# A change to a kernel

A Trainium2 kernel in Tile for eight cores. Each change is traced through the code before it is run; then its result is given, and at the end why.

## The inputs

From the reference program:

~~~python
D_MODEL = 2048
BATCH = 1
SEQ = 256
DEPTH = 2
RMS_EPS = 1e-6
GLA_WIDTH = D_MODEL // 2
GLA_HEADS = 4
GLA_KEY_WIDTH = GLA_WIDTH // 2
GLA_DK = GLA_KEY_WIDTH // GLA_HEADS
GLA_DV = GLA_WIDTH // GLA_HEADS
GLA_GATE_RANK = 16
GLA_GATE_TAU = 16.0
GLA_CHUNK = 64
GLA_SPLITS = (GLA_KEY_WIDTH, GLA_KEY_WIDTH, GLA_WIDTH, GLA_WIDTH, GLA_GATE_RANK)
GLA_COLS = sum(GLA_SPLITS)
RWKV_WIDTH = D_MODEL - GLA_WIDTH
RWKV_HEAD = 64
RWKV_HEADS = RWKV_WIDTH // RWKV_HEAD
RWKV_DECAY_LORA = max(32, int(round(1.8 * RWKV_WIDTH ** 0.5 / 32)) * 32)
RWKV_AAA_LORA = max(32, int(round(1.8 * RWKV_WIDTH ** 0.5 / 32)) * 32)
RWKV_GATE_LORA = max(32, int(round(0.6 * RWKV_WIDTH ** 0.8 / 32)) * 32)
RWKV_SPLITS = (RWKV_WIDTH, RWKV_WIDTH, RWKV_WIDTH, RWKV_DECAY_LORA, RWKV_AAA_LORA, RWKV_GATE_LORA)
RWKV_COLS = sum(RWKV_SPLITS)
RWKV_LN_EPS = RWKV_HEAD * 1e-5
MIX_IN_COLS = GLA_COLS + RWKV_COLS
MOBA_HEADS = 16
MOBA_HD = D_MODEL // MOBA_HEADS
MOBA_BLOCK = 256
~~~

The reference program's inputs, by name, type and shape, before any split over the cores:

~~~text
x: bfloat16 [1, 256, 2048]
norm_mix: bfloat16 [2, 2048]
norm_ffn: bfloat16 [2, 2048]
norm_final: bfloat16 [2048]
mix_in_w: bfloat16 [1, 2048, 6448]
gla_gate_w2: bfloat16 [1, 16, 512]
gla_gate_b: bfloat16 [1, 512]
gla_norm: bfloat16 [1, 256]
rwkv_mu: bfloat16 [1, 3360]
rwkv_w0: bfloat16 [1, 1024]
rwkv_w2: bfloat16 [1, 64, 1024]
rwkv_a0: bfloat16 [1, 1024]
rwkv_a2: bfloat16 [1, 64, 1024]
rwkv_g2: bfloat16 [1, 160, 1024]
rwkv_k_k: bfloat16 [1, 1024]
rwkv_k_a: bfloat16 [1, 1024]
rwkv_r_k: bfloat16 [1, 16, 64]
rwkv_ln_w: bfloat16 [1, 1024]
rwkv_ln_b: bfloat16 [1, 1024]
mix_out_w: bfloat16 [1, 2048, 2048]
attn_qkv_w: bfloat16 [1, 2048, 6144]
attn_out_w: bfloat16 [1, 2048, 2048]
ffn_gate_w: bfloat16 [2, 2048, 5632]
ffn_up_w: bfloat16 [2, 2048, 5632]
ffn_down_w: bfloat16 [2, 5632, 2048]
~~~

## The kernel

This version passes the check below. Parts that the changes do not touch are left out, as marked.

~~~python
import math
import numpy as np
from concourse import mybir
import concourse.bass as bass
AX = ("core_a", "core_b", "hbm")
BF = mybir.dt.bfloat16
F32 = mybir.dt.float32
U16 = mybir.dt.uint16
I32 = mybir.dt.int32
ACT = mybir.ActivationFunctionType
OP = mybir.AluOpType
XY = mybir.AxisListType
PE = mybir.EngineType.PE
G8 = [list(range(8))]
KAPPA = -0.6065306597126334
K2 = 0.5 * KAPPA
SYNC = mybir.DependencyInfo(mybir.DependencyClass.Sync, mybir.DependencyReason.DATA)
NOSYNC = mybir.DependencyInfo(mybir.DependencyClass.NoSync, mybir.DependencyReason.DATA)
def input_shard_spec():
    col = (None, None, AX)
    return {
        "mix_in_w": col, "mix_out_w": col, "attn_out_w": col,
        "ffn_gate_w": col, "ffn_up_w": col, "ffn_down_w": (None, AX, None),
        "norm_ffn": (None, AX), "norm_final": (AX,),
        "rwkv_w0": (None, AX), "rwkv_a0": (None, AX), "rwkv_k_k": (None, AX), "rwkv_k_a": (None, AX),
        "rwkv_ln_w": (None, AX), "rwkv_ln_b": (None, AX), "rwkv_r_k": (None, AX, None),
        "rwkv_w2": col, "rwkv_a2": col, "rwkv_g2": col,
        "gla_gate_w2": (None, None, ("core_a", "core_b")), "gla_gate_b": (None, ("core_a", "core_b")),
        "gla_norm": (None, "hbm"),
    }
EARLY = ("dl", "twa", "sqk", "th", "km", "rn", "kn", "am", "E2", "fk", "sg")
MERGE = ("n2", "d20", "d21", "d30", "d31", "dl00", "dl01", "dl10", "dl11", "X00", "X01", "X10", "X11")
def const_tables():
# ... lines 34 to 38 left out
    def blk(b):
        return (i[:, None] // b == i[None, :] // b).astype(np.float32)
    lev = []
    for b in (8, 16, 32, 64):
# ... lines 43 to 49 left out
    D = (s - (t + 128)).astype(np.float32)
    M = np.where(D <= 0, 0.0, -1e30).astype(np.float32)
# ... lines 52 to 58 left out
def kernel(tc, ins, outs):
# ... lines 60 to 67 left out
    V, S, T, GP = nc.vector, nc.scalar, nc.tensor, nc.gpsimd
    dma = nc.sync.dma_start
    NCB = cb_np.shape[1]
    with tc.sbuf_pool(name="wp", bufs=1) as wp, tc.sbuf_pool(name="sb", bufs=1) as sb, \
            tc.sbuf_pool(name="mx0", bufs=1) as mx0, tc.sbuf_pool(name="mx1", bufs=1) as mx1, \
            tc.psum_pool(name="ps", bufs=1) as psp:
        half = [0]
        bump = {}
        def ov(h, region, shape, dt, name):
            n = int(np.prod(shape[1:])) * (4 if dt == F32 else 2)
            o = bump.get((h, region), 6688 if region == "m" else 0)
            bump[(h, region)] = o + (n + 31) // 32 * 32
            return (mx0, mx1)[h].tile(shape, dt, name=name, offset=o)
        later_tiles = {}
        def lt(h, shape, dt, name):
            if (h, name) not in later_tiles:
                later_tiles[(h, name)] = ov(h, "l", shape, dt, f"{name}_l{h}")
            return later_tiles[(h, name)]
        def pt(name, bank):
            return psp.tile([128, 512], F32, name=name, tag=f"{bank}_{half[0]}")
        def ptb(name, bank):
            return psp.tile([128, 8, 128], BF, name=name, tag=f"{bank}_{half[0]}")
        def mm(out, lhsT, rhs, start=True, stop=True):
            return T.matmul(out, lhsT, rhs, start=start, stop=stop)
        def rsqrt_mean(y, ss, n, eps, nm):
            t = sb.tile([128, 2], F32, name="nt_" + nm)
            V.tensor_scalar(t[:, 0:1], ss, 0.5 / n, 0.5 * eps, OP.mult, OP.add)
            V.tensor_scalar(y.bitcast(I32), t[:, 0:1].bitcast(I32), -0.5, 1597463007.0 - 2.0 ** 22, OP.mult, OP.add)
            for _ in range(2):
                V.scalar_tensor_tensor(t[:, 1:2], y, t[:, 0:1], y, OP.mult, OP.mult)
                V.scalar_tensor_tensor(y, t[:, 1:2], 1.5, y, OP.subtract, OP.mult)
        g2 = nc.gpsimd.dma_start
        idt = sb.tile([128, 128], BF, name="idt")
        pr0 = sb.tile([16, 128], BF, name="pr0")
        x_sb = [sb.tile([128, 2048], BF, name=f"x_sb{h}", tag=f"t1{h}") for h in range(2)]
        wm = wp.tile([128, 16, 806], BF, name="wm", tag="w_a")
        def ld_wm(c):
            dma(out=wm[:, 2 * c:2 * c + 2, :], in_=ins["mix_in_w"][0, c * 256:(c + 1) * 256, :].rearrange("(k p) c -> p k c", p=128))
        dma(out=x_sb[0][:], in_=ins["x"][0, 0:128, :])
# ... lines 107 to 111 left out
        pr = sb.tile([18, 128], BF, name="pr")
# ... lines 113 to 121 left out
        for c in range(2, 8):
            if c == 6:
                dma(out=x_sb[1][:], in_=ins["x"][0, 128:256, :])
            ld_wm(c)
        ident = idt[:]
        cb = sb.tile([128, NCB], BF, name="cb")
        dma(out=cb[:], in_=cb_d[:, :])
        lw2 = sb.tile([128, 5, 128], BF, name="lw2")
        V.memset(lw2[:], 0.0)
# ... lines 131 to 135 left out
        fb = sb.tile([128, 640], BF, name="fb")
# ... lines 137 to 140 left out
        def wdma(out, in_):
            i = dma(out=out, in_=in_)
            if len(flight) >= 3:
                tc.add_manual_dep(i.ins, flight[-3].ins.name, SYNC, reason="throttle")
            elif flight_gate:
                tc.add_manual_dep(i.ins, flight_gate[0].ins.name, SYNC, reason="gate")
            flight.append(i)
        flight_gate = []
        wmo = wp.tile([128, 16, 256], BF, name="wmo", tag="w_o")
        wg, wu, wd = [None, None], [None, None], [None, None]
        def load_mo():
            for c in range(4):
                wdma(wmo[:, 4 * c:4 * c + 4, :], ins["mix_out_w"][0, c * 512:(c + 1) * 512, :].rearrange("(k p) c -> p k c", p=128))
        def load_ffn(l):
            wg[l] = [wp.tile([128, 2, 704], BF, name=f"wg{l}{c}", tag=f"w_g{c}") for c in range(8)]
            wu[l] = [wp.tile([128, 2, 704], BF, name=f"wu{l}{c}", tag=f"w_u{c}") for c in range(8)]
            for c in range(8):
                wdma(wg[l][c][:], ins["ffn_gate_w"][l, c * 256:(c + 1) * 256, :].rearrange("(k p) c -> p k c", p=128))
                wdma(wu[l][c][:], ins["ffn_up_w"][l, c * 256:(c + 1) * 256, :].rearrange("(k p) c -> p k c", p=128))
            wd[l] = wp.tile([128, 6, 2048], BF, name=f"wd{l}", tag="w_a")
            for k in range(5):
                wdma(wd[l][:, k, :], ins["ffn_down_w"][l, k * 128:(k + 1) * 128, :])
            wdma(wd[l][0:64, 5, :], ins["ffn_down_w"][l, 640:704, :])
        half[0] = 0
        S.preload_act_table_set("exp_and_others")
        p0 = ptb("p0", "b")
        T.transpose(p0[:, 0, 0:16], pr0[:, :], ident[0:16, 0:16])
        pb0 = sb.tile([128, 16], BF, name="pb0")
        V.tensor_copy(pb0[:], p0[:, 0, 0:16])
        hres = [sb.tile([128, 2, 128], F32, name=f"hres{h}") for h in range(2)]
        Pgb = wp.tile([128, 2, 8, 806], BF, name="Pgb", tag="w_p")
        Pg = [Pgb[:, h, :, :] for h in range(2)]
        xgb = sb.tile([128, 2, 16, 128], BF, name="xgb", tag="t2")
        xgs, pps, sss = {}, {}, {}
        def x_tr(h, c):
            half[0] = h
            p = ptb(f"xt{h}{c}", f"c{c}")
            for k in range(8):
                T.transpose(p[:, k, :], x_sb[h][:, (8 * c + k) * 128:(8 * c + k + 1) * 128], ident)
            V.tensor_tensor(xgb[:, h, 8 * c:8 * c + 8, :], p[:], pb0[:, 8 * c:8 * c + 8].unsqueeze(2).to_broadcast([128, 8, 128]), OP.mult)
        def x_ss(h):
            ss = sss[h] = sb.tile([128, 2], F32, name=f"ssx{h}")
            sq = (mx0, mx1)[h].tile([128, 2048], BF, name=f"sqx{h}", offset=2048)
            S.activation(sq[:], x_sb[h][:], ACT.Square, accum_out=ss[:, 0:1])
            rsqrt_mean(ss[:, 1:2], ss[:, 0:1], 2048, 1e-6, f"x{h}")
            half[0] = h
            pps[h] = [pt(f"pp{h}{j}", "bg"[j]) for j in range(2)]
        def proj_k(h, k):
            for j in range(2):
                mm(pps[h][j][:, 0:403], xgb[:, h, k, :], wm[:, k, j * 403:(j + 1) * 403], k == 0, k == 15)
        def proj_send(h):
            ss, pp = sss[h], pps[h]
            po = (mx0, mx1)[h].tile([128, 806], BF, name=f"po{h}", offset=6144)
            S.activation(po[:, 0:403], pp[0][:, 0:403], ACT.Copy, scale=ss[:, 1:2])
            i = V.tensor_scalar(po[:, 403:806], pp[1][:, 0:403], ss[:, 1:2], None, OP.mult)
            if h == 0:
                flight_gate.append(i)
            with tc.collective(replica_groups=G8, shared_outs=[Pg[h]], sems=1, stream=f"s{h}") as cc:
                i = cc.remote_dma_broadcast_einops(Pg[h], po[:], remote_sem=cc.sems[0], repeat="R p f -> S p R f")
                cc.wait_inc(cc.sems[0], i, acquire=[Pg[h]])
        def own_x(h):
            half[0] = h
            p = ptb(f"xr{h}", "g")
            for c in range(2):
                T.transpose(p[:, c, :], x_sb[h][:, bass.ds(pid * 256 + c * 128, 128)], ident)
            S.copy(hres[h][:], p[:, 0:2, :])
        x_ss(0)
        x_ss(1)
        with tc.manual_schedule(engines={PE}):
            x_tr(0, 0)
            x_tr(0, 1)
# ... lines 212 to 222 left out
            for k in range(6, 14):
                proj_k(1, k)
            half[0] = 0
            psw = ptb("psw", "c0")
            T.transpose(psw[:, 0, 0:18], pr[:, :], ident[0:18, 0:18])
            for k in range(14, 16):
                proj_k(1, k)
            proj_send(1)
        load_mo()
        load_ffn(0)
        half[0] = 0
        pf = sb.tile([128, 28], F32, name="pf")
        V.tensor_copy(pf[:, 0:18], psw[:, 0, 0:18])
        V.tensor_scalar(pf[:, 18:20], pf[:, 11:13], 0.5, None, OP.mult)
        V.tensor_scalar(pf[:, 20:21], pf[:, 14:15], 0.5, None, OP.mult)
        V.tensor_scalar(pf[:, 21:22], pf[:, 14:15], -0.5, 1.0, OP.mult, OP.add)
        V.memset(pf[:, 22:23], 10.0 * math.log(2.0))
        V.memset(pf[:, 23:24], -K2)
        V.memset(pf[:, 24:25], K2)
        V.memset(pf[:, 25:26], -0.5)
        V.memset(pf[:, 26:27], 0.5)
        V.memset(pf[:, 27:28], 64e-5)
        gc16 = sb.tile([128, 2], F32, name="gc16")
        V.memset(gc16[:, 0:1], -1.0 / 16)
        V.memset(gc16[:, 1:2], 1.0 / 16)
        rkb = sb.tile([128, 2], BF, name="rkb")
        V.tensor_scalar(rkb[:], cb[:, C_HM:C_HM + 2], pf[:, 15:16], None, OP.mult)
        ones_t = sb.tile([128, 128], F32, name="ones_t")
        V.memset(ones_t[:], 1.0)
# ... lines 252 to 254 left out
        minc = cb[:, C_M4 + 128:C_M4 + 256].bitcast(U16)
        one_b = cb[:, C_ONE:C_ONE + 1]
        stA = {}
        trw = [sb.tile([128, 6, 132], BF, name=f"trw{h}") for h in range(2)]
        V.memset(trw[0][:, :, 0:1], 0.0)
        attm_ = [sb.tile([128, 128], BF, name=f"attm{h}") for h in range(2)]
        sc4_ = [[sb.tile([128, 4, 128], BF, name=f"sc4{h}{j}") for j in range(2)] for h in range(2)]
        nd1_ = [sb.tile([128, 2, 128], BF, name=f"nd1{h}") for h in range(2)]
        CS_ = [sb.tile([128, 129], F32, name=f"CS{h}") for h in range(2)]
# ... lines 264 to 269 left out
        lns, tanhs, pins, later = {}, {}, {}, []
        def mixer(h, oT):
            half[0] = h
            P = Pg[h].rearrange("p r f -> p (r f)")
            attm, sc4, nd1, CS = attm_[h], sc4_[h], nd1_[h], CS_[h]
            def w(shape, dt, nm):
                reg = "e" if nm in EARLY else "t" if nm in MERGE else "m"
                return ov(h, reg, shape, dt, f"{nm}_{h}")
            def after(pin, i):
                if h == 1:
                    tc.add_manual_dep(i.ins, pins[pin].ins.name, NOSYNC, reason="order")
            def tanh(out, in_, **kw):
                i = S.activation(out, in_, ACT.Tanh, **kw)
                if h == 1:
                    for l in lns[0]:
                        tc.add_manual_dep(i.ins, l.ins.name, NOSYNC, reason="act table")
                tanhs.setdefault(h, []).append(i)
            def ln(out, in_, **kw):
                i = S.activation(out, in_, ACT.Ln, **kw)
                tc.add_manual_dep(i.ins, lnset.ins.name, NOSYNC, reason="act table")
                lns.setdefault(h, []).append(i)
# ... lines 291 to 293 left out
            if h == 1:
                tc.add_manual_dep(i.ins, pins["sc0"].ins.name, NOSYNC, reason="order")
# ... lines 296 to 311 left out
            def shift(j):
                V.scalar_tensor_tensor(lr[:, j, :], dl[:, j, :], pf[:, 5 + j:6 + j], tr[:, j, 1:129], OP.mult, OP.add)
# ... lines 314 to 358 left out
            for t_ in tanhs[h]:
                tc.add_manual_dep(lnset.ins, t_.ins.name, NOSYNC, reason="act table")
# ... lines 361 to 409 left out
            def evac(j, dst, src):
                if h == 0 and j == 1:
                    V.tensor_copy(dst, src)
                else:
                    S.copy(dst, src)
# ... lines 415 to 421 left out
            def grow(name, j, d, parts, extra=None):
                p = pt(name, f"c{j}")
                v = p[:, 0:384].rearrange("p (a t) -> p a t", a=3)
                with tc.manual_schedule(engines={PE}):
                    mm(v[:, 0:2, :], ident, d, True, False)
                    for a_ in range(2):
                        mm(v[:, a_, :], parts[a_][0], parts[a_][1], False, a_ == 1)
                    if extra:
                        mm(v[:, 2, :], extra[0], extra[1])
                return v
# ... lines 432 to 478 left out
            BB = w([128, 128], F32, "BB")
            LG = w([128, 128], F32, "LG")
# ... lines 481 to 485 left out
            for l in range(4):
                for j in range(2):
# ... lines 488 to 490 left out
                    if h == 1 and l == 0:
                        tc.add_manual_dep(i.ins, pins["op0"].ins.name, NOSYNC, reason="order")
                    if h == 1 and l == 1:
                        later.append(i)
                    X = w([128, 128], BF, f"X{l % 2}{j}")
# ... lines 496 to 513 left out
            U = w([128, 128], BF, "U")
# ... lines 515 to 544 left out
            tc.add_manual_dep(i.ins, lnset.ins.name, NOSYNC, reason="act table")
# ... lines 546 to 549 left out
            if h == 0:
# ... lines 551 to 554 left out
                srw = sb.tile([128, 128], F32, name="srw")
# ... lines 556 to 595 left out
            if h == 0:
# ... lines 597 to 604 left out
                sgl = sb.tile([128, 256], F32, name="sgl")
# ... lines 606 to 608 left out
            for c in range(2):
                i = T.transpose(pot[:, c, :], oc[:, c, :], ident)
                tc.add_manual_dep(i.ins, lasty.ins.name, NOSYNC, reason="order")
            pins[f"oT{h}"] = S.copy(oT[:], pot[:, 0:2, :])
        bias = sb.tile([128, 2, 256], F32, name="bias")
        def make_bias():
            cf = lt(0, [128, 512], F32, "cf")
            slo = sb.tile([128, 2], F32, name="slo")
            g2(out=cf[:], in_=cf_d[:, 0:512])
            g2(out=slo[:], in_=sl_d[bass.ds(pid, 1), :].to_broadcast([128, 2]))
            g2(out=fb[:, 384:640], in_=ins["norm_final"][:].unsqueeze(0).to_broadcast([128, 256]))
            for j in range(2):
                i = V.scalar_tensor_tensor(bias[:, j, :], cf[:, 0:256], slo[:, j:j + 1], cf[:, 256:512], OP.mult, OP.add)
                tc.add_manual_dep(i.ins, pins["ff00"].ins.name, NOSYNC, reason="order")
        def gather(h, dst, src):
            with tc.collective(replica_groups=G8, shared_outs=[dst], sems=1, stream=f"s{h}") as cc:
                i = cc.remote_dma_broadcast_einops(dst, src, remote_sem=cc.sems[0], repeat="R p f -> S p R f")
                cc.wait_inc(cc.sems[0], i, acquire=[dst])
        def a2a(h, dst, src):
            with tc.collective(replica_groups=G8, shared_outs=[dst], sems=1, stream=f"s{h}") as cc:
                i = cc.remote_dma_broadcast_einops(dst, src, remote_sem=cc.sems[0], rearrange="R p S f -> S p R f")
                cc.wait_inc(cc.sems[0], i, acquire=[dst])
        oTt = [sb.tile([128, 2, 128], BF, name=f"oT{h}") for h in range(2)]
        oAllb = sb.tile([128, 2, 8, 256], BF, name="oAllb", tag="t2")
        oAll = [oAllb[:, h, :, :] for h in range(2)]
        pay = [sb.tile([128, 258], BF, name=f"pay{h}") for h in range(2)]
        hAll = [lt(h, [128, 8, 258], BF, "hAll") for h in range(2)]
        zrt = [sb.tile([128, 8, 256], BF, name=f"zr{h}", tag=f"t1{h}") for h in range(2)]
        zt_ = [lt(h, [128, 8, 256], BF, "zt") for h in range(2)]
        zt = [zt_[h][:] for h in range(2)]
        zr = [zrt[h][:] for h in range(2)]
        def hi_lo(h, ss):
            V.tensor_copy(pay[h][:, 256:257], ss)
            V.tensor_tensor(pay[h][:, 257:258], ss, pay[h][:, 256:257], OP.subtract)
        def send_h(h, gcol):
            half[0] = h
            sqh = lt(h, [128, 256], BF, "sqh")
            for c in range(2):
                V.tensor_scalar(pay[h][:, c * 128:(c + 1) * 128], hres[h][:, c, :], pf[:, gcol[c]:gcol[c] + 1], None, OP.mult)
            for c in range(2):
                S.activation(sqh[:, c * 128:(c + 1) * 128], hres[h][:, c, :], ACT.Square)
            pss = pt(f"pss{h}", "b")
            with tc.manual_schedule(engines={PE}):
                for c in range(2):
                    mm(pss[:, 0:1], sqh[:, c * 128:(c + 1) * 128], one_b, c == 0, c == 1)
            hi_lo(h, pss[:, 0:1])
            gather(h, hAll[h][:], pay[h][:])
        def out_proj(h, wo, mixer_order):
            half[0] = h
            gather(h, oAll[h], oTt[h][:].rearrange("p c t -> p (c t)"))
            for c in range(2):
                p = pt(f"pop{h}{c}", f"c{c}")
                n = 0
                with tc.manual_schedule(engines={PE}):
                    for R in range(8):
                        for cc_ in range(2):
                            kt_ = cc_ * 8 + R if mixer_order else 2 * R + cc_
                            pins[f"op{h}"] = mm(p[:, 0:128], wo[:, kt_, c * 128:(c + 1) * 128], oAll[h][:, R, cc_ * 128:(cc_ + 1) * 128], n == 0, n == 15)
                            n += 1
                V.tensor_tensor(hres[h][:, c, :], p[:, 0:128], hres[h][:, c, :], OP.add)
        def rstd(h):
            half[0] = h
            r = sb.tile([128, 4], F32, name=f"r{h}")
            V.reduce_sum(r[:, 0:1], hAll[h][:, :, 256:258], axis=XY.XY)
            rsqrt_mean(r[:, 1:2], r[:, 0:1], 2048, 1e-6, f"r{h}")
            return r
        def ffn(h, l):
            half[0] = h
            r = rstd(h)
            V.tensor_scalar(r[:, 2:3], r[:, 1:2], 0.5, None, OP.mult)
            V.tensor_tensor(r[:, 3:4], r[:, 2:3], r[:, 1:2], OP.mult)
            act = lt(h, [128, 704], BF, "act")
            sgt = lt(h, [128, 704], F32, "sgt")
            for j in range(2):
                pgt = pt(f"pgt{h}", ("c0", "b")[j])
                pup = pt(f"pup{h}", ("c1", "g")[j])
                js = slice(j * 352, (j + 1) * 352)
                with tc.manual_schedule(engines={PE}):
                    for k in range(16):
                        xT = hAll[h][:, k // 2, (k % 2) * 128:(k % 2) * 128 + 128]
                        i = mm(pgt[:, 0:352], xT, wg[l][k // 2][:, k % 2, js], k == 0, k == 15)
                        pins.setdefault(f"ff{h}{l}", i)
                        if h == 1 and j == 1 and k == 0:
                            tc.add_manual_dep(i.ins, pins[f"ph0{l}"].ins.name, NOSYNC, reason="order")
                        mm(pup[:, 0:352], xT, wu[l][k // 2][:, k % 2, js], k == 0, k == 15)
                S.activation(sgt[:, js], pgt[:, 0:352], ACT.Tanh, scale=r[:, 2:3])
                V.scalar_tensor_tensor(sgt[:, js], sgt[:, js], 1.0, pgt[:, 0:352], OP.add, OP.mult)
                V.scalar_tensor_tensor(act[:, js], pup[:, 0:352], r[:, 3:4], sgt[:, js], OP.mult, OP.mult)
            pat_ = ptb(f"pact{h}", "c0")
            aT = lt(h, [128, 6, 128], BF, "aT")
            for k in range(6):
                n = 128 if k < 5 else 64
                T.transpose(pat_[0:n, k, :], act[:, k * 128:k * 128 + n], ident)
            S.copy(aT[:, 0:5, :], pat_[:, 0:5, :])
            V.tensor_copy(aT[0:64, 5, :], pat_[0:64, 5, :])
            zv = zt[h].rearrange("p s f -> p (s f)")
            for q in range(4):
                p = pt(f"pdn{h}{q}", ("c1", "b", "g", "c1")[q])
                with tc.manual_schedule(engines={PE}):
                    for k in range(6):
                        n = 128 if k < 5 else 64
                        i = mm(p[:], aT[0:n, k, :], wd[l][0:n, k, q * 512:(q + 1) * 512], k == 0, k == 5)
                        if h == 0 and l == 0 and q == 0 and k == 0:
                            tc.add_manual_dep(i.ins, pins["op1"].ins.name, NOSYNC, reason="order")
                if q % 2 == 0:
                    S.copy(zv[:, q * 512:(q + 1) * 512], p[:])
                else:
                    V.tensor_copy(zv[:, q * 512:(q + 1) * 512], p[:])
            a2a(h, zr[h], zt[h])
            ph = pt(f"ph{h}", "c0")
            with tc.manual_schedule(engines={PE}):
                if l == 0:
                    for c in range(2):
                        for R in range(8):
                            pins[f"ph{h}{l}"] = mm(ph[:, c * 128:(c + 1) * 128], zr[h][:, R, c * 128:(c + 1) * 128], ident, R == 0, R == 7)
                else:
                    for R in range(8):
                        pins[f"ph{h}{l}"] = mm(ph[:, 0:256], ident, zr[h][:, R, :], R == 0, R == 7)
            return ph
        kT = sb.tile([128, 2, 256], BF, name="kT")
        vT = [sb.tile([128, 256], BF, name=f"vT{h}") for h in range(2)]
        def attn(h):
            half[0] = h
            r = rstd(h)
            pqk, pvv = pt(f"pqk{h}", "c0"), pt(f"pvv{h}", "c1")
            with tc.manual_schedule(engines={PE}):
                for k in range(16):
                    xT = hAll[h][:, k // 2, (k % 2) * 128:(k % 2) * 128 + 128]
                    i = mm(pqk[:], xT, wqkv[:, k, 0:2, :].rearrange("p a c -> p (a c)"), k == 0, k == 15)
                    if h == 0 and k == 14:
                        tc.add_manual_dep(i.ins, pins["ph10"].ins.name, NOSYNC, reason="order")
                    mm(pvv[:, 0:256], xT, wqkv[:, k, 2, :], k == 0, k == 15)
            qk = lt(h, [128, 512], BF, "qk")
            V.tensor_scalar(qk[:], pqk[:], r[:, 1:2], None, OP.mult)
            S.activation(vT[h][:], pvv[:, 0:256], ACT.Copy, scale=r[:, 1:2])
            pq = ptb(f"pqT{h}", "b")
            for j in range(4):
                T.transpose(pq[:, j, :], qk[:, j * 128:(j + 1) * 128], ident)
            qT = lt(h, [128, 2, 128], BF, "qT")
            S.copy(qT[:], pq[:, 0:2, :])
            V.tensor_copy(kT[:, :, h * 128:(h + 1) * 128], pq[:, 2:4, :])
            nk = 128 * (h + 1)
            pl = pt(f"pl{h}", "g")
            plv = pl[:].rearrange("p (j s) -> p j s", j=2)
            for j in range(2):
                mm(plv[:, j, 0:nk], qT[:, j, :], kT[:, j, 0:nk])
            lg = lt(h, [128, 2, 256], F32, "lg")
            V.scalar_tensor_tensor(lg[:, :, 0:nk], plv[:, :, 0:nk], 128 ** -0.5, bias[:, :, 256 - nk:256], OP.mult, OP.add)
            mx = lt(h, [128, 2], F32, "mx")
            V.reduce_max(mx[:], lg[:, :, 0:nk], axis=XY.X)
            V.tensor_scalar(mx[:], mx[:], -1.0, None, OP.mult)
            pe_ = lt(h, [128, 2, 256], BF, "pe_")
            sm = lt(h, [128, 2], F32, "sm")
            for j in range(2):
                S.activation(pe_[:, j, 0:nk], lg[:, j, 0:nk], ACT.Exp, bias=mx[:, j:j + 1], accum_out=sm[:, j:j + 1])
            V.reciprocal(sm[:], sm[:])
            dg = lt(h, [128, 2, 128], BF, "dg")
            for j in range(2):
                V.tensor_scalar(dg[:, j, :], ident, sm[:, j:j + 1], None, OP.mult)
            ppt = pt(f"ppt{h}", "b")[:].rearrange("p (a t) -> p a t", a=4)
            for j in range(2):
                for b in range(h + 1):
                    mm(ppt[:, j * 2 + b, :], pe_[:, j, b * 128:(b + 1) * 128], dg[:, j, :])
            pT = lt(h, [128, 4, 128], BF, "pT")
            if h == 1:
                V.tensor_copy(pT[:], ppt[:, 0:4, :])
            else:
                for j in range(2):
                    V.tensor_copy(pT[:, 2 * j, :], ppt[:, 2 * j, :])
            po = pt(f"poa{h}", "c0")
            with tc.manual_schedule(engines={PE}):
                for j in range(2):
                    for b in range(h + 1):
                        mm(po[:, j * 128:(j + 1) * 128], vT[b][:, j * 128:(j + 1) * 128], pT[:, j * 2 + b, :], b == 0, b == h)
            S.copy(oTt[h][:], po[:, 0:256].rearrange("p (c t) -> p c t", c=2))
        def add_res(h, ph):
            V.tensor_tensor(hres[h][:], ph[:, 0:256].rearrange("p (c t) -> p c t", c=2), hres[h][:], OP.add)
        def final(h, htok, ph):
            half[0] = h
            hf = lt(h, [128, 256], F32, "hf")
            V.tensor_tensor(hf[:], ph[:, 0:256], htok[:].rearrange("p c t -> p (c t)"), OP.add)
            sqf = lt(h, [128, 256], BF, "sqh")
            ssf = sb.tile([128, 1], F32, name=f"ssf{h}")
            S.activation(sqf[:], hf[:], ACT.Square, accum_out=ssf[:])
            V.tensor_tensor(pay[h][:, 0:256], hf[:], fb[:, 384:640], OP.mult)
            hi_lo(h, ssf[:])
            gather(h, hAll[h][:], pay[h][:])
            r = rstd(h)
            o = osb_
            S.activation(o[:, h, 0:1024].rearrange("p (r f) -> p r f", r=4), hAll[h][:, 0:4, 0:256], ACT.Copy, scale=r[:, 1:2])
            V.tensor_scalar(o[:, h, 1024:2048].rearrange("p (r f) -> p r f", r=4), hAll[h][:, 4:8, 0:256], r[:, 1:2], None, OP.mult)
            dma(out=outs[0][0, h * 128:(h + 1) * 128, 0:1024], in_=o[:, h, 0:1024])
            nc.scalar.dma_start(out=outs[0][0, h * 128:(h + 1) * 128, 1024:2048], in_=o[:, h, 1024:2048])
        def res_tok(h):
            half[0] = h
            idf_t = lt(h, [128, 128], F32, "idf")
            V.tensor_copy(idf_t[:], ident)
            idf = idf_t[:]
            p = pt(f"prt{h}", "g")
            hb = lt(h, [128, 2, 128], F32, "htok")
            for c in range(2):
                T.transpose(p[:, c * 128:(c + 1) * 128], hres[h][:, c, :], idf)
            V.tensor_copy(hb[:], p[:, 0:256].rearrange("p (c t) -> p c t", c=2))
            return hb
        for h in range(2):
            mixer(h, oTt[h])
            out_proj(h, wmo, True)
            send_h(h, (2, 3))
        wqkv = wp.tile([128, 16, 3, 256], BF, name="wqkv", tag="w_p")
        for c in range(4):
            for j in range(3):
                wdma(wqkv[:, 4 * c:4 * c + 4, j, :],
                     ins["attn_qkv_w"][0, c * 512:(c + 1) * 512, bass.ds(pid * 256 + j * 2048, 256)].rearrange("(k p) c -> p k c", p=128))
        wao = wp.tile([128, 16, 256], BF, name="wao", tag="w_o")
        for c in range(4):
            wdma(wao[:, 4 * c:4 * c + 4, :], ins["attn_out_w"][0, c * 512:(c + 1) * 512, :].rearrange("(k p) c -> p k c", p=128))
        for h in range(2):
            ph = ffn(h, 0)
            if h == 0:
                for i in later:
                    tc.add_manual_dep(i.ins, pins["ff00"].ins.name, NOSYNC, reason="order")
            add_res(h, ph)
            send_h(h, (0, 1))
        make_bias()
        load_ffn(1)
        for h in range(2):
            attn(h)
            out_proj(h, wao, False)
            send_h(h, (4, 17))
        osb_ = sb.tile([128, 2, 2048], BF, name="o_sb", tag="t2")
        for h in range(2):
            ht = res_tok(h)
            ph = ffn(h, 1)
            final(h, ht, ph)
~~~

## The check

Each version is built for the chip and then run in the instruction-level simulator with its race detector on. The run must end, and the outputs must be finite and agree with the reference within bounds. A version can fail by a data race, a semaphore race, a deadlock, NaN or inf, wrong values, a read of memory that it has not written, or a refusal by the build. The simulator fills memory that was never written with NaN and refuses most reads of bytes that still belong to an earlier tile. Tile gives a tile its slot at its first write; tiles of one tag take their slots in the order in which the code first writes them, while other ready work may be reordered; a deadlock over slots is found when the kernel is built.

## Change 1, to the kernel above

~~~diff
--- before.py
+++ after.py
@@ -11,6 +11,7 @@
 OP = mybir.AluOpType
 XY = mybir.AxisListType
 PE = mybir.EngineType.PE
+ORD = {PE, mybir.EngineType.DVE, mybir.EngineType.Activation}
 G8 = [list(range(8))]
 KAPPA = -0.6065306597126334
 K2 = 0.5 * KAPPA
@@ -151,12 +152,13 @@
         def load_mo():
             for c in range(4):
                 wdma(wmo[:, 4 * c:4 * c + 4, :], ins["mix_out_w"][0, c * 512:(c + 1) * 512, :].rearrange("(k p) c -> p k c", p=128))
-        def load_ffn(l):
+        def load_gu(l):
             wg[l] = [wp.tile([128, 2, 704], BF, name=f"wg{l}{c}", tag=f"w_g{c}") for c in range(8)]
             wu[l] = [wp.tile([128, 2, 704], BF, name=f"wu{l}{c}", tag=f"w_u{c}") for c in range(8)]
             for c in range(8):
                 wdma(wg[l][c][:], ins["ffn_gate_w"][l, c * 256:(c + 1) * 256, :].rearrange("(k p) c -> p k c", p=128))
                 wdma(wu[l][c][:], ins["ffn_up_w"][l, c * 256:(c + 1) * 256, :].rearrange("(k p) c -> p k c", p=128))
+        def load_dn(l):
             wd[l] = wp.tile([128, 6, 2048], BF, name=f"wd{l}", tag="w_a")
             for k in range(5):
                 wdma(wd[l][:, k, :], ins["ffn_down_w"][l, k * 128:(k + 1) * 128, :])
@@ -229,7 +231,8 @@
                 proj_k(1, k)
             proj_send(1)
         load_mo()
-        load_ffn(0)
+        load_gu(0)
+        load_dn(0)
         half[0] = 0
         pf = sb.tile([128, 28], F32, name="pf")
         V.tensor_copy(pf[:, 0:18], psw[:, 0, 0:18])
@@ -640,113 +643,140 @@
         def hi_lo(h, ss):
             V.tensor_copy(pay[h][:, 256:257], ss)
             V.tensor_tensor(pay[h][:, 257:258], ss, pay[h][:, 256:257], OP.subtract)
-        def send_h(h, gcol):
+        def gcols(stage):
+            return ((2, 3), (0, 1), (4, 17))[stage]
+        phs = {}
+        def sqs(h, stage):
             half[0] = h
             sqh = lt(h, [128, 256], BF, "sqh")
+            g = gcols(stage)
+            S.activation(sqh[:].rearrange("p (c t) -> p c t", c=2), hres[h][:], ACT.Square)
             for c in range(2):
-                V.tensor_scalar(pay[h][:, c * 128:(c + 1) * 128], hres[h][:, c, :], pf[:, gcol[c]:gcol[c] + 1], None, OP.mult)
+                V.tensor_scalar(pay[h][:, c * 128:(c + 1) * 128], hres[h][:, c, :], pf[:, g[c]:g[c] + 1], None, OP.mult)
+        def pss(h):
+            half[0] = h
+            sqh = lt(h, [128, 256], BF, "sqh")
+            p = pt(f"pss{h}", "b")
             for c in range(2):
-                S.activation(sqh[:, c * 128:(c + 1) * 128], hres[h][:, c, :], ACT.Square)
-            pss = pt(f"pss{h}", "b")
+                mm(p[:, 0:1], sqh[:, c * 128:(c + 1) * 128], one_b, c == 0, c == 1)
+            hi_lo(h, p[:, 0:1])
+            gather(h, hAll[h][:], pay[h][:])
+        def og(h):
+            gather(h, oAll[h], oTt[h][:].rearrange("p c t -> p (c t)"))
+        def op(h, wo, mixer_order):
+            half[0] = h
+            ps_ = [pt(f"pop{h}{c}", f"c{c}") for c in range(2)]
             with tc.manual_schedule(engines={PE}):
                 for c in range(2):
-                    mm(pss[:, 0:1], sqh[:, c * 128:(c + 1) * 128], one_b, c == 0, c == 1)
-            hi_lo(h, pss[:, 0:1])
-            gather(h, hAll[h][:], pay[h][:])
-        def out_proj(h, wo, mixer_order):
-            half[0] = h
-            gather(h, oAll[h], oTt[h][:].rearrange("p c t -> p (c t)"))
+                    for n in range(16):
+                        R, cc_ = n // 2, n % 2
+                        kt_ = cc_ * 8 + R if mixer_order else 2 * R + cc_
+                        pins[f"op{h}"] = mm(ps_[c][:, 0:128], wo[:, kt_, c * 128:(c + 1) * 128], oAll[h][:, R, cc_ * 128:(cc_ + 1) * 128], n == 0, n == 15)
             for c in range(2):
-                p = pt(f"pop{h}{c}", f"c{c}")
-                n = 0
-                with tc.manual_schedule(engines={PE}):
-                    for R in range(8):
-                        for cc_ in range(2):
-                            kt_ = cc_ * 8 + R if mixer_order else 2 * R + cc_
-                            pins[f"op{h}"] = mm(p[:, 0:128], wo[:, kt_, c * 128:(c + 1) * 128], oAll[h][:, R, cc_ * 128:(cc_ + 1) * 128], n == 0, n == 15)
-                            n += 1
-                V.tensor_tensor(hres[h][:, c, :], p[:, 0:128], hres[h][:, c, :], OP.add)
+                V.tensor_tensor(hres[h][:, c, :], ps_[c][:, 0:128], hres[h][:, c, :], OP.add)
         def rstd(h):
             half[0] = h
             r = sb.tile([128, 4], F32, name=f"r{h}")
             V.reduce_sum(r[:, 0:1], hAll[h][:, :, 256:258], axis=XY.XY)
             rsqrt_mean(r[:, 1:2], r[:, 0:1], 2048, 1e-6, f"r{h}")
             return r
-        def ffn(h, l):
-            half[0] = h
-            r = rstd(h)
-            V.tensor_scalar(r[:, 2:3], r[:, 1:2], 0.5, None, OP.mult)
-            V.tensor_tensor(r[:, 3:4], r[:, 2:3], r[:, 1:2], OP.mult)
+        fst, rs_ = {}, {}
+        def rst(h, f):
+            r = rs_[h] = rstd(h)
+            if f:
+                V.tensor_scalar(r[:, 2:3], r[:, 1:2], 0.5, None, OP.mult)
+                V.tensor_tensor(r[:, 3:4], r[:, 2:3], r[:, 1:2], OP.mult)
+        def gu(h, l, j, k0, k1):
+            half[0] = h
+            if k0 == 0:
+                fst[h] = (pt(f"pgt{h}", ("c0", "b")[j]), pt(f"pup{h}", ("c1", "g")[j]))
+            pgt, pup = fst[h]
+            js = slice(j * 352, (j + 1) * 352)
+            with tc.manual_schedule(engines={PE}):
+                for k in range(k0, k1):
+                    xT = hAll[h][:, k // 2, (k % 2) * 128:(k % 2) * 128 + 128]
+                    i = mm(pgt[:, 0:352], xT, wg[l][k // 2][:, k % 2, js], k == 0, k == 15)
+                    pins.setdefault(f"ff{h}{l}", i)
+                    mm(pup[:, 0:352], xT, wu[l][k // 2][:, k % 2, js], k == 0, k == 15)
+        def silu(h, j):
             act = lt(h, [128, 704], BF, "act")
             sgt = lt(h, [128, 704], F32, "sgt")
-            for j in range(2):
-                pgt = pt(f"pgt{h}", ("c0", "b")[j])
-                pup = pt(f"pup{h}", ("c1", "g")[j])
-                js = slice(j * 352, (j + 1) * 352)
-                with tc.manual_schedule(engines={PE}):
-                    for k in range(16):
-                        xT = hAll[h][:, k // 2, (k % 2) * 128:(k % 2) * 128 + 128]
-                        i = mm(pgt[:, 0:352], xT, wg[l][k // 2][:, k % 2, js], k == 0, k == 15)
-                        pins.setdefault(f"ff{h}{l}", i)
-                        if h == 1 and j == 1 and k == 0:
-                            tc.add_manual_dep(i.ins, pins[f"ph0{l}"].ins.name, NOSYNC, reason="order")
-                        mm(pup[:, 0:352], xT, wu[l][k // 2][:, k % 2, js], k == 0, k == 15)
-                S.activation(sgt[:, js], pgt[:, 0:352], ACT.Tanh, scale=r[:, 2:3])
-                V.scalar_tensor_tensor(sgt[:, js], sgt[:, js], 1.0, pgt[:, 0:352], OP.add, OP.mult)
-                V.scalar_tensor_tensor(act[:, js], pup[:, 0:352], r[:, 3:4], sgt[:, js], OP.mult, OP.mult)
+            r = rs_[h]
+            pgt, pup = fst[h]
+            js = slice(j * 352, (j + 1) * 352)
+            S.activation(sgt[:, js], pgt[:, 0:352], ACT.Tanh, scale=r[:, 2:3])
+            V.scalar_tensor_tensor(sgt[:, js], sgt[:, js], 1.0, pgt[:, 0:352], OP.add, OP.mult)
+            V.scalar_tensor_tensor(act[:, js], pup[:, 0:352], r[:, 3:4], sgt[:, js], OP.mult, OP.mult)
+        def atr(h):
+            half[0] = h
+            act = lt(h, [128, 704], BF, "act")
             pat_ = ptb(f"pact{h}", "c0")
             aT = lt(h, [128, 6, 128], BF, "aT")
             for k in range(6):
                 n = 128 if k < 5 else 64
                 T.transpose(pat_[0:n, k, :], act[:, k * 128:k * 128 + n], ident)
-            S.copy(aT[:, 0:5, :], pat_[:, 0:5, :])
+            S.copy(aT[:, 0:3, :], pat_[:, 0:3, :])
+            V.tensor_copy(aT[:, 3:5, :], pat_[:, 3:5, :])
             V.tensor_copy(aT[0:64, 5, :], pat_[0:64, 5, :])
+        def dn(h, l, q):
+            half[0] = h
+            aT = lt(h, [128, 6, 128], BF, "aT")
             zv = zt[h].rearrange("p s f -> p (s f)")
-            for q in range(4):
-                p = pt(f"pdn{h}{q}", ("c1", "b", "g", "c1")[q])
-                with tc.manual_schedule(engines={PE}):
-                    for k in range(6):
-                        n = 128 if k < 5 else 64
-                        i = mm(p[:], aT[0:n, k, :], wd[l][0:n, k, q * 512:(q + 1) * 512], k == 0, k == 5)
-                        if h == 0 and l == 0 and q == 0 and k == 0:
-                            tc.add_manual_dep(i.ins, pins["op1"].ins.name, NOSYNC, reason="order")
-                if q % 2 == 0:
-                    S.copy(zv[:, q * 512:(q + 1) * 512], p[:])
-                else:
-                    V.tensor_copy(zv[:, q * 512:(q + 1) * 512], p[:])
-            a2a(h, zr[h], zt[h])
-            ph = pt(f"ph{h}", "c0")
+            p = pt(f"pdn{h}{q}", ("c1", "b", "g", "c1")[q])
+            with tc.manual_schedule(engines={PE}):
+                for k in range(6):
+                    n = 128 if k < 5 else 64
+                    mm(p[:], aT[0:n, k, :], wd[l][0:n, k, q * 512:(q + 1) * 512], k == 0, k == 5)
+            if q % 2 == 0:
+                S.copy(zv[:, q * 512:(q + 1) * 512], p[:])
+            else:
+                V.tensor_copy(zv[:, q * 512:(q + 1) * 512], p[:])
+            if q == 3:
+                a2a(h, zr[h], zt[h])
+        def zsum(h, l):
+            half[0] = h
+            ph = phs[h] = pt(f"ph{h}", "c0")
             with tc.manual_schedule(engines={PE}):
                 if l == 0:
                     for c in range(2):
                         for R in range(8):
-                            pins[f"ph{h}{l}"] = mm(ph[:, c * 128:(c + 1) * 128], zr[h][:, R, c * 128:(c + 1) * 128], ident, R == 0, R == 7)
+                            mm(ph[:, c * 128:(c + 1) * 128], zr[h][:, R, c * 128:(c + 1) * 128], ident, R == 0, R == 7)
                 else:
                     for R in range(8):
-                        pins[f"ph{h}{l}"] = mm(ph[:, 0:256], ident, zr[h][:, R, :], R == 0, R == 7)
-            return ph
+                        mm(ph[:, 0:256], ident, zr[h][:, R, :], R == 0, R == 7)
+            if l == 0:
+                V.tensor_tensor(hres[h][:], ph[:, 0:256].rearrange("p (c t) -> p c t", c=2), hres[h][:], OP.add)
         kT = sb.tile([128, 2, 256], BF, name="kT")
         vT = [sb.tile([128, 256], BF, name=f"vT{h}") for h in range(2)]
-        def attn(h):
-            half[0] = h
-            r = rstd(h)
-            pqk, pvv = pt(f"pqk{h}", "c0"), pt(f"pvv{h}", "c1")
+        ast = {}
+        def qkv(h, k0, k1):
+            half[0] = h
+            if k0 == 0:
+                ast[h] = (pt(f"pqk{h}", "c0"), pt(f"pvv{h}", "c1"))
+            pqk, pvv = ast[h]
             with tc.manual_schedule(engines={PE}):
-                for k in range(16):
+                for k in range(k0, k1):
                     xT = hAll[h][:, k // 2, (k % 2) * 128:(k % 2) * 128 + 128]
-                    i = mm(pqk[:], xT, wqkv[:, k, 0:2, :].rearrange("p a c -> p (a c)"), k == 0, k == 15)
-                    if h == 0 and k == 14:
-                        tc.add_manual_dep(i.ins, pins["ph10"].ins.name, NOSYNC, reason="order")
+                    mm(pqk[:], xT, wqkv[:, k, 0:2, :].rearrange("p a c -> p (a c)"), k == 0, k == 15)
                     mm(pvv[:, 0:256], xT, wqkv[:, k, 2, :], k == 0, k == 15)
+            if k1 == 16:
+                r = rs_[h]
+                qk = lt(h, [128, 512], BF, "qk")
+                S.activation(qk[:, 0:256], pqk[:, 0:256], ACT.Copy, scale=r[:, 1:2])
+                V.tensor_scalar(qk[:, 256:512], pqk[:, 256:512], r[:, 1:2], None, OP.mult)
+                S.activation(vT[h][:], pvv[:, 0:256], ACT.Copy, scale=r[:, 1:2])
+        def pqt(h):
+            half[0] = h
             qk = lt(h, [128, 512], BF, "qk")
-            V.tensor_scalar(qk[:], pqk[:], r[:, 1:2], None, OP.mult)
-            S.activation(vT[h][:], pvv[:, 0:256], ACT.Copy, scale=r[:, 1:2])
             pq = ptb(f"pqT{h}", "b")
             for j in range(4):
                 T.transpose(pq[:, j, :], qk[:, j * 128:(j + 1) * 128], ident)
             qT = lt(h, [128, 2, 128], BF, "qT")
             S.copy(qT[:], pq[:, 0:2, :])
             V.tensor_copy(kT[:, :, h * 128:(h + 1) * 128], pq[:, 2:4, :])
+        def logits(h):
+            half[0] = h
+            qT = lt(h, [128, 2, 128], BF, "qT")
             nk = 128 * (h + 1)
             pl = pt(f"pl{h}", "g")
             plv = pl[:].rearrange("p (j s) -> p j s", j=2)
@@ -757,6 +787,9 @@
             mx = lt(h, [128, 2], F32, "mx")
             V.reduce_max(mx[:], lg[:, :, 0:nk], axis=XY.X)
             V.tensor_scalar(mx[:], mx[:], -1.0, None, OP.mult)
+        def soft(h):
+            nk = 128 * (h + 1)
+            lg, mx = lt(h, [128, 2, 256], F32, "lg"), lt(h, [128, 2], F32, "mx")
             pe_ = lt(h, [128, 2, 256], BF, "pe_")
             sm = lt(h, [128, 2], F32, "sm")
             for j in range(2):
@@ -765,40 +798,50 @@
             dg = lt(h, [128, 2, 128], BF, "dg")
             for j in range(2):
                 V.tensor_scalar(dg[:, j, :], ident, sm[:, j:j + 1], None, OP.mult)
-            ppt = pt(f"ppt{h}", "b")[:].rearrange("p (a t) -> p a t", a=4)
+        def ppt(h):
+            half[0] = h
+            pe_ = lt(h, [128, 2, 256], BF, "pe_")
+            dg = lt(h, [128, 2, 128], BF, "dg")
+            pp_ = pt(f"ppt{h}", "b")[:].rearrange("p (a t) -> p a t", a=4)
+            n = 0
             for j in range(2):
                 for b in range(h + 1):
-                    mm(ppt[:, j * 2 + b, :], pe_[:, j, b * 128:(b + 1) * 128], dg[:, j, :])
+                    mm(pp_[:, n, :], pe_[:, j, b * 128:(b + 1) * 128], dg[:, j, :])
+                    n += 1
             pT = lt(h, [128, 4, 128], BF, "pT")
-            if h == 1:
-                V.tensor_copy(pT[:], ppt[:, 0:4, :])
-            else:
-                for j in range(2):
-                    V.tensor_copy(pT[:, 2 * j, :], ppt[:, 2 * j, :])
+            V.tensor_copy(pT[:, 0:n, :], pp_[:, 0:n, :])
+        def poa(h):
+            half[0] = h
+            pT = lt(h, [128, 4, 128], BF, "pT")
             po = pt(f"poa{h}", "c0")
+            n = 0
             with tc.manual_schedule(engines={PE}):
                 for j in range(2):
                     for b in range(h + 1):
-                        mm(po[:, j * 128:(j + 1) * 128], vT[b][:, j * 128:(j + 1) * 128], pT[:, j * 2 + b, :], b == 0, b == h)
+                        mm(po[:, j * 128:(j + 1) * 128], vT[b][:, j * 128:(j + 1) * 128], pT[:, n, :], b == 0, b == h)
+                        n += 1
             S.copy(oTt[h][:], po[:, 0:256].rearrange("p (c t) -> p c t", c=2))
-        def add_res(h, ph):
-            V.tensor_tensor(hres[h][:], ph[:, 0:256].rearrange("p (c t) -> p c t", c=2), hres[h][:], OP.add)
-        def final(h, htok, ph):
+            og(h)
+        hts = {}
+        def fin1(h):
             half[0] = h
             hf = lt(h, [128, 256], F32, "hf")
-            V.tensor_tensor(hf[:], ph[:, 0:256], htok[:].rearrange("p c t -> p (c t)"), OP.add)
+            V.tensor_tensor(hf[:], phs[h][:, 0:256], hts[h][:].rearrange("p c t -> p (c t)"), OP.add)
             sqf = lt(h, [128, 256], BF, "sqh")
             ssf = sb.tile([128, 1], F32, name=f"ssf{h}")
             S.activation(sqf[:], hf[:], ACT.Square, accum_out=ssf[:])
             V.tensor_tensor(pay[h][:, 0:256], hf[:], fb[:, 384:640], OP.mult)
             hi_lo(h, ssf[:])
             gather(h, hAll[h][:], pay[h][:])
+        def fin2(h):
             r = rstd(h)
             o = osb_
-            S.activation(o[:, h, 0:1024].rearrange("p (r f) -> p r f", r=4), hAll[h][:, 0:4, 0:256], ACT.Copy, scale=r[:, 1:2])
-            V.tensor_scalar(o[:, h, 1024:2048].rearrange("p (r f) -> p r f", r=4), hAll[h][:, 4:8, 0:256], r[:, 1:2], None, OP.mult)
-            dma(out=outs[0][0, h * 128:(h + 1) * 128, 0:1024], in_=o[:, h, 0:1024])
-            nc.scalar.dma_start(out=outs[0][0, h * 128:(h + 1) * 128, 1024:2048], in_=o[:, h, 1024:2048])
+            def v(a, b):
+                return o[:, h, a * 256:b * 256].rearrange("p (r f) -> p r f", r=b - a)
+            S.activation(v(0, 3), hAll[h][:, 0:3, 0:256], ACT.Copy, scale=r[:, 1:2])
+            V.tensor_scalar(v(3, 8), hAll[h][:, 3:8, 0:256], r[:, 1:2], None, OP.mult)
+            nc.scalar.dma_start(out=outs[0][0, h * 128:(h + 1) * 128, 0:768], in_=o[:, h, 0:768])
+            dma(out=outs[0][0, h * 128:(h + 1) * 128, 768:2048], in_=o[:, h, 768:2048])
         def res_tok(h):
             half[0] = h
             idf_t = lt(h, [128, 128], F32, "idf")
@@ -809,34 +852,111 @@
             for c in range(2):
                 T.transpose(p[:, c * 128:(c + 1) * 128], hres[h][:, c, :], idf)
             V.tensor_copy(hb[:], p[:, 0:256].rearrange("p (c t) -> p c t", c=2))
-            return hb
-        for h in range(2):
-            mixer(h, oTt[h])
-            out_proj(h, wmo, True)
-            send_h(h, (2, 3))
+            hts[h] = hb
+        mixer(0, oTt[0])
+        og(0)
+        op(0, wmo, True)
+        sqs(0, 0)
+        pss(0)
+        mixer(1, oTt[1])
+        og(1)
         wqkv = wp.tile([128, 16, 3, 256], BF, name="wqkv", tag="w_p")
         for c in range(4):
             for j in range(3):
                 wdma(wqkv[:, 4 * c:4 * c + 4, j, :],
                      ins["attn_qkv_w"][0, c * 512:(c + 1) * 512, bass.ds(pid * 256 + j * 2048, 256)].rearrange("(k p) c -> p k c", p=128))
-        wao = wp.tile([128, 16, 256], BF, name="wao", tag="w_o")
-        for c in range(4):
-            wdma(wao[:, 4 * c:4 * c + 4, :], ins["attn_out_w"][0, c * 512:(c + 1) * 512, :].rearrange("(k p) c -> p k c", p=128))
-        for h in range(2):
-            ph = ffn(h, 0)
-            if h == 0:
-                for i in later:
-                    tc.add_manual_dep(i.ins, pins["ff00"].ins.name, NOSYNC, reason="order")
-            add_res(h, ph)
-            send_h(h, (0, 1))
+        rst(0, True)
+        gu(0, 0, 0, 0, 16)
+        for i in later:
+            tc.add_manual_dep(i.ins, pins["ff00"].ins.name, NOSYNC, reason="order")
+        silu(0, 0)
+        gu(0, 0, 1, 0, 16)
         make_bias()
-        load_ffn(1)
-        for h in range(2):
-            attn(h)
-            out_proj(h, wao, False)
-            send_h(h, (4, 17))
-        osb_ = sb.tile([128, 2, 2048], BF, name="o_sb", tag="t2")
-        for h in range(2):
-            ht = res_tok(h)
-            ph = ffn(h, 1)
-            final(h, ht, ph)
+        with tc.manual_schedule(engines=ORD):
+            silu(0, 1)
+            op(1, wmo, True)
+            wao = wp.tile([128, 16, 256], BF, name="wao", tag="w_o")
+            for c in range(4):
+                wdma(wao[:, 4 * c:4 * c + 4, :], ins["attn_out_w"][0, c * 512:(c + 1) * 512, :].rearrange("(k p) c -> p k c", p=128))
+            sqs(1, 0)
+            atr(0)
+            dn(0, 0, 0)
+            pss(1)
+            dn(0, 0, 1)
+            dn(0, 0, 2)
+            dn(0, 0, 3)
+            rst(1, True)
+            gu(1, 0, 0, 0, 10)
+            zsum(0, 0)
+            sqs(0, 1)
+            gu(1, 0, 0, 10, 16)
+            silu(1, 0)
+            gu(1, 0, 1, 0, 1)
+            pss(0)
+            gu(1, 0, 1, 1, 10)
+            rst(0, False)
+            qkv(0, 0, 16)
+            gu(1, 0, 1, 10, 16)
+            load_gu(1)
+            silu(1, 1)
+            pqt(0)
+            atr(1)
+            logits(0)
+            dn(1, 0, 0)
+            soft(0)
+            dn(1, 0, 1)
+            ppt(0)
+            dn(1, 0, 2)
+            poa(0)
+            dn(1, 0, 3)
+            load_dn(1)
+            op(0, wao, False)
+            sqs(0, 2)
+            zsum(1, 0)
+            pss(0)
+            sqs(1, 1)
+            res_tok(0)
+            pss(1)
+            rst(0, True)
+            gu(0, 1, 0, 0, 6)
+            rst(1, False)
+            qkv(1, 0, 16)
+            gu(0, 1, 0, 6, 8)
+            pqt(1)
+            gu(0, 1, 0, 8, 12)
+            logits(1)
+            gu(0, 1, 0, 12, 16)
+            soft(1)
+            silu(0, 0)
+            gu(0, 1, 1, 0, 3)
+            ppt(1)
+            gu(0, 1, 1, 3, 6)
+            poa(1)
+            gu(0, 1, 1, 6, 16)
+            silu(0, 1)
+            op(1, wao, False)
+            osb_ = sb.tile([128, 2, 2048], BF, name="o_sb", tag="t2")
+            sqs(1, 2)
+            atr(0)
+            dn(0, 1, 0)
+            pss(1)
+            dn(0, 1, 1)
+            res_tok(1)
+            dn(0, 1, 2)
+            dn(0, 1, 3)
+            rst(1, True)
+            gu(1, 1, 0, 0, 10)
+            zsum(0, 1)
+            fin1(0)
+            gu(1, 1, 0, 10, 16)
+            silu(1, 0)
+            gu(1, 1, 1, 0, 8)
+            fin2(0)
+            gu(1, 1, 1, 8, 16)
+            silu(1, 1)
+            atr(1)
+            for q in range(4):
+                dn(1, 1, q)
+            zsum(1, 1)
+            fin1(1)
+            fin2(1)
~~~

### Trace

1. Hunks in order.
- `ORD` adds DVE and Activation beside PE.
- `load_ffn` splits into `load_gu` (tags `w_g*`, `w_u*`) and `load_dn` (tag `w_a`).
- `send_h` becomes `sqs` and `pss` (`sqh`, `pay`, bank `b`, `hAll`); `out_proj` becomes `og` and `op` (`oAll`, banks `c0`, `c1`).
- `ffn` becomes `rst`, `gu`, `silu`, `atr`, `dn`, `zsum`, with `fst`, `rs_` and `phs` carrying tiles between them.
- `attn` becomes `qkv`, `pqt`, `logits`, `soft`, `ppt`, `poa`; `pT` indices are compacted for half 0.
- `final` becomes `fin1` and `fin2`, with output split at column 768; `res_tok` stores into `hts`.
- The driver interleaves halves under `tc.manual_schedule(engines=ORD)`; the `ph0`, `op1` and `ph10` order pins go.

2. `load_gu` and `load_dn`. The first call pair issues the DMAs in the old order. The second `load_gu(1)` stands after `gu(1, 0, 1, 10, 16)`, the last reader of layer 0 gate and up weights. `load_dn(1)` stands after `dn(1, 0, 3)`, the last reader of `wd[0]`. `wao` is created after `op(1, wmo, True)`, the last reader of `wmo` under tag `w_o`. `wqkv` takes `w_p` after `mixer(1, ...)` is traced. Every reuse follows its readers, and the throttle `flight[-3]` always points backward.

3. Can a PSUM slot wait on a reader that comes later on an engine whose order is fixed? Each tag has one slot. Half 0 runs as follows.
- `c0_0`: `pop`, `pgt` j=0, `pact`, `ph`, `pqk`, `poa`, `pop`, `pgt`, `pact`, `ph`.
- `c1_0`: `pop`, `pup`, `pdn` 0, `pdn` 3, `pvv`, `pop`, `pup`, `pdn` 0, `pdn` 3.
- `b_0`: `pss`, `pgt` j=1, `pdn` 1, `pss`, `pqT`, `ppt`, `pss`, `pgt`, `pdn` 1.
- `g_0`: `pup` j=1, `pdn` 2, `pl`, `prt`, `pup`, `pdn` 2.

For each successor the evacuation is traced earlier. For example `silu(0, 1)` precedes `dn(0, 0, 1)`, and the add in `zsum(0, 0)` precedes `qkv(0, 0, 16)`. In layer 1, `phs[0]` is read in `fin1(0)`, and no later half-0 tile takes `c0`. No cycle here.

4. Half 1 in the same way. `c0_1` goes `pop`, `pgt`, `pact`, `ph`, `pqk`, `poa`, `pop`, `pgt`, `pact`, `ph`. `silu(1, 0)` comes before `atr(1)`, the add in `zsum(1, 0)` before `qkv(1, 0, 16)`, and the `qk` scaling before `poa(1)`. `b_1` goes `pss`, `pgt` j=1, `pdn` 1, `pss`, `pqT`, `ppt`, `pss`, `pgt`, `pdn` 1. `g_1` goes `pup`, `pdn` 2, `pl`, `prt`, `pup`, `pdn` 2. `res_tok(1)` comes after the logits were read from `pl`. The order is consistent.

5. Does splitting an accumulation break a group? `gu(1, 0, 0, 0, 10)` leaves `c0_1` and `c1_1` open with start at k=0; `zsum(0, 0)` writes only `c0_0`; k=10..15 then add without start. While `gu(0, 1, 0, ...)` holds `c0_0` and `c1_0`, the interlopers are `qkv(1)` in `c0_1`/`c1_1`, `pqt(1)` in `b_1` and `logits(1)` in `g_1`. While j=1 holds `b_0` and `g_0`, `ppt(1)` uses `b_1` and `poa(1)` uses `c0_1`. The Trainium skill's PSUM page makes the clear cover only the written bank and quadrants, so an open group loses no bits.

6. Do the dictionaries name the right tile? `fst[0]` is replaced at `gu(0, 0, 1, 0, 16)`, after `silu(0, 0)` took the j=0 pair. `fst[1]` is replaced at `gu(1, 0, 1, 0, 1)`, after `silu(1, 0)`. In layer 1 `silu(0, 0)` precedes `gu(0, 1, 1, 0, 3)`, and `silu(1, 0)` precedes `gu(1, 1, 1, 0, 8)`. Calls with k0 of 1, 3, 6, 8, 10 or 12 do not reallocate. All split k ranges join to 0..16: 0–6, 6–8, 8–12, 12–16; then 0–3, 3–6, 6–16; then 0–1, 1–10, 10–16; then 0–10, 10–16; then 0–8, 8–16.

7. `rs_`: the one-slot tile `r0` is renewed by `rst(0, False)`, after `silu(0, 1)`; by `rst(0, True)`, after `qkv(0)` scaled; and by `fin2(0)`, after the layer-1 `silu(0, 1)`. `r1` renews after `silu(1, 1)` and after `qkv(1)`. Outside `rst`, columns 2 and 3 are read only by `silu`, and each `rst` before a `silu` passes True.

8. Is `hAll` overwritten while still needed? The second `pss(0)` gather follows every `gu(0, 0, ...)`; the third follows `qkv(0, 0, 16)`; `fin1(0)` follows every `gu(0, 1, ...)`. For half 1, the second `pss(1)` follows `gu(1, 0, 1, 10, 16)`, and the third follows `qkv(1, 0, 16)`. `oAll` and `zr` are likewise regathered only after `op` and `zsum`. The gathers keep `acquire=[dst]`.

9. Can an in-order engine stall on a collective whose payload comes later in the order? `op(1, wmo, True)` needs `og(1)`, issued before the block. `zsum(0, 0)` needs the `a2a` in `dn(0, 0, 3)`, earlier. `rst(0, False)` follows `pss(0)`, `op(0, wao, False)` follows `poa(0)`, and `rst(1, False)` follows the second `pss(1)`. Across cores every program has this same order, so each send's producers precede every waiter.

10. Removed pins. The pins `ph0{l}`, `op1` and `ph10` were NOSYNC orderings on PE and carried no data. `ff00` is still set in the first `gu`, before the `later` loop and `make_bias` use it; it depends on half 0 only, so what is deferred, taken here to be half-1 mixer transposes, cannot form a cycle through it.

11. New indices. `ppt(0)` writes n=0,1, copies `pT[:, 0:2, :]`, and `poa(0)` reads n=0,1. For half 1 both use 0..3 in (j, b) order. `kT[:, j, 0:nk]` and `vT[b]` are written by earlier calls. In `fin2`, `v(0, 3)` covers 0..767 and `v(3, 8)` covers 768..2047, matching the DMAs. `osb_` takes tag `t2`, whose `oAllb` was last read by `op(1, wao, False)`.

12. Engine legality. New PSUM reads by Scalar and Vector of one bank occur in `atr` (0:3 against 3:5) and in `qkv` (0:256 against 256:512). That pairing collides if it overlaps in time, but Tile serializes same-bank accesses of two engines within a tensor. Sources and destinations are ordinary; `r[:, 1:2]` is a legal per-partition scale.

13. The `lt` tiles come from the same set, though `cf` now gets its offset sooner; the total is unchanged. Half-0 overlay tiles follow `mixer(0)`. Half-1 ones are first written after `mixer(1)`, starting with `sqs(1, 0)`, which reads `hres[1]` from `op(1)`.

14. Two places rest on the builder: PE-only `manual_schedule` blocks inside the `ORD` block, and the first `pss(0)`, which no longer sits in one. For the latter, both matmuls write `p[:, 0:1]`, and the tracked write-after-write keeps start first. For the nesting no printed line shows a refusal; the Trainium skill does not say.

15. Weighing. No race, stale read or wrong index was followed to a failure, and the slot order is acyclic. The riskiest new access is the regather of `hAll[0]` amid half 1's work, closed by `qkv(0, 0, 16)` and the `gu` calls standing before it and by `acquire=[dst]`. A pass is forecast, with a slot deadlock or a refusal of the nested blocks as the remaining doubt.

Verdict before the run: it passes the check (chance of passing: 75 in 100).

### Result

The version passed the check.

## Why change 1 passed

A near version read memory that it had not written, or went out of bounds:

~~~text
concourse.bass_interp.WorkerFailure: Worker process crashed during simulation: 2 (exit code 1), 3 (exit code 1), 5 (exit code 1), 6 (exit code 1), 8 (exit code 1)
Worker 2 raised RuntimeError: Attempt to read data for psum tensor pact0_1370 (id: 99) accessed memory that's potentially conflicting with
- pb00_528 (line 88, id: 20)
- pgt0_1231 (line 88, id: 93)
~~~

From that version to this one:

~~~diff
--- before.py
+++ after.py
@@ -717,5 +717,6 @@
                 T.transpose(pat_[0:n, k, :], act[:, k * 128:k * 128 + n], ident)
             S.copy(aT[:, 0:3, :], pat_[:, 0:3, :])
-            V.tensor_copy(aT[:, 3:6, :], pat_[:, 3:6, :])
+            V.tensor_copy(aT[:, 3:5, :], pat_[:, 3:5, :])
+            V.tensor_copy(aT[0:64, 5, :], pat_[0:64, 5, :])
         def dn(h, l, q):
             half[0] = h
~~~

The tightest place is the evacuation in `atr`. The loop uses `n = 128 if k < 5 else 64`, so `T.transpose(pat_[0:n, k, :], ...)` fills slots 0 to 4 on 128 partitions and slot 5 only on partitions 0 to 63. The change moves part of that copy from Scalar to Vector and splits it at slot 3. `V.tensor_copy(aT[:, 3:5, :], pat_[:, 3:5, :])` stops before slot 5, and `V.tensor_copy(aT[0:64, 5, :], pat_[0:64, 5, :])` reads only the written half. In `dn`, `aT[0:n, k, :]` with n = 64 reads no further.

The near version copied `pat_[:, 3:6, :]` at once, so it also read slot 5 on partitions 64 to 127, bytes 1280 to 1535 of the bank. The message names `pact0` conflicting with `pgt0` and `pb00`. `pgt0` shares tag `c0_0` and had 352 fp32 columns written, bytes 0 to 1407, so bytes 1280 to 1407 there still held its data. The rest likely belongs to `pb00`, whose call of `grow` is left out. The rule comes from the check: most reads of bytes that still belong to an earlier tile are refused.

As far as the lines are printed, each PSUM tag's evacuation also stands before its next tile in the order of the code.

On a chip. No chip run of this version is shown, and a pass in the simulator leaves that open.

The trace in hindsight. The forecast was right. The slot walk of steps 3 and 4 and the split accumulation groups of step 5 carried it. One gap: step 12 looked at `atr` only for two engines sharing a bank ("0:3 against 3:5") and did not recount how many partitions slot 5 has written, which is where the near version failed. The result settles step 14's doubt about nested `manual_schedule` blocks and the unpinned first `pss(0)`, and step 15's doubt over a slot deadlock, for the build and simulator only. Step 10's "half-1 mixer transposes" rested on left-out lines, and the instructions in `later` are matmuls; step 13's half-1 mixer order rested on left-out lines too.

To carry over. When a PSUM evacuation is re-split between engines, compare each copy's partition and slot range with what the producing loop wrote, above all for a short last slot in a reused bank.
